# A change to a kernel

A Trainium2 kernel in Tile. Each change is traced through the code before it is run; then its result is given, and at the end why.

## The inputs

From the reference program:

~~~python
D_MODEL = 1024
BATCH = 1
SEQ = 512
DEPTH = 2
N_MIXERS = 2
D_FF = 2816
CONV_WIDTH = 31
DN_HEADS = 8
DN_HEAD_DIM = 128
DN_WIDTH = DN_HEADS * DN_HEAD_DIM
SHORT_CONV = 4
CHUNK = 64
N_CONV_LAYERS = (DEPTH + 1) // 2
N_DN_LAYERS = DEPTH // 2
N_SUB = 3
EPS = 1e-6
FFN_RES_WEIGHT = 0.5
kernel_name = "hybrid_conformer_gated_deltanet_block"
_drawn_inputs = setup_inputs
def setup_inputs(seed: int = 0) -> dict:
    key = jax.random.key(seed)
    ks = iter(jax.random.split(key, 32))
    f32 = jnp.float32
    D, F, W, H = D_MODEL, D_FF, DN_WIDTH, DN_HEADS
    NA, NB = N_CONV_LAYERS, N_DN_LAYERS
    def nrm(shape, fan_in, mult=1.0):
        return jax.random.normal(next(ks), shape, f32) * (mult * fan_in ** -0.5)
    def small(shape, s=0.02):
        return jax.random.normal(next(ks), shape, f32) * s
    x = jax.random.normal(next(ks), (BATCH, SEQ, D), f32)
    c = jax.random.normal(next(ks), (BATCH, D), f32)
    norm_g = 1.0 + small((DEPTH, N_SUB, D))
    w_ada = nrm((DEPTH, D, N_SUB * 3 * D), D, 0.2)
    b_ada = small((DEPTH, N_SUB * 3 * D))
    w_ffn_in = nrm((DEPTH, 2, D, 2 * F), D)
    w_ffn_out = nrm((DEPTH, 2, F, D), F)
    cm_w_glu = nrm((NA, D, 2 * D), D)
    cm_b_glu = small((NA, 2 * D))
    cm_w_dw = nrm((NA, CONV_WIDTH, D), CONV_WIDTH)
    cm_b_dw = small((NA, D))
    cm_ln_g = 1.0 + small((NA, D))
    cm_ln_b = small((NA, D))
    cm_w_pw = nrm((NA, D, D), D)
    cm_b_pw = small((NA, D))
    dn_w_in = nrm((NB, D, 4 * W + 2 * H), D)
    dn_w_sconv = nrm((NB, SHORT_CONV, 3 * W), SHORT_CONV)
    dn_a_log = jnp.log(jax.random.uniform(next(ks), (NB, H), f32, 1.0, 16.0))
    dt = jnp.exp(jax.random.uniform(next(ks), (NB, H), f32, np.log(1e-3), np.log(1e-1)))
    dn_dt_bias = dt + jnp.log(-jnp.expm1(-dt))
    dn_o_g = 1.0 + small((NB, DN_HEAD_DIM))
    dn_w_out = nrm((NB, W, D), W)
    final_g = 1.0 + small((D,))
    return {"x": x, "c": c, "norm_g": norm_g, "w_ada": w_ada, "b_ada": b_ada,
            "w_ffn_in": w_ffn_in, "w_ffn_out": w_ffn_out,
            "cm_w_glu": cm_w_glu, "cm_b_glu": cm_b_glu, "cm_w_dw": cm_w_dw, "cm_b_dw": cm_b_dw,
            "cm_ln_g": cm_ln_g, "cm_ln_b": cm_ln_b, "cm_w_pw": cm_w_pw, "cm_b_pw": cm_b_pw,
            "dn_w_in": dn_w_in, "dn_w_sconv": dn_w_sconv, "dn_a_log": dn_a_log,
            "dn_dt_bias": dn_dt_bias, "dn_o_g": dn_o_g, "dn_w_out": dn_w_out,
            "final_g": final_g}
def setup_inputs(seed=0):
    import zlib
    import numpy as np
    out = dict(_drawn_inputs(seed))
    spreads = {}
    factors = {'cm_b_glu': 4.29,
     'cm_ln_g': 3.774,
     'cm_ln_b': 4.385,
     'dn_o_g': 25.821,
     'final_g': 7.595,
     'cm_b_pw': 4.418}
    for name, (base, spread) in spreads.items():
        noise = np.random.default_rng([zlib.crc32(name.encode()), seed]).standard_normal(out[name].shape)
        drawn = base * np.exp(spread * noise) if base else spread * noise
        out[name] = __import__('jax').numpy.asarray(drawn.astype(out[name].dtype))
    for name, factor in factors.items():
        out[name] = (out[name] * factor).astype(out[name].dtype)
    return out
~~~

## The kernel

This version passes the check below. Parts that the changes do not touch are left out, as marked.

~~~python
from contextlib import ExitStack
import concourse.bass as bass
import concourse.tile as tile
from concourse import mybir
from concourse._compat import with_exitstack
F32 = mybir.dt.float32
F32R = mybir.dt.float32r
BF16 = mybir.dt.bfloat16
AF = mybir.ActivationFunctionType
ALU = mybir.AluOpType
AX = mybir.AxisListType
PSUM = bass.MemoryType.PSUM
P = 128
T = 512
H2 = T // 2
D = 1024
KT = D // P
NG = T // P
FF = 2816
NPAIR = FF // P
NH = NPAIR // 2
HEADS = 8
CH = 64
NCH = T // CH
DEPTH = 2
EPS = 1e-6
TAPS = 31
SHORT = 4
WPRI = 100
# ... lines 30 to 35 stand in the diff
QL = [0,8,8,8,8,8,8,8]
CV = 6
PQ = [3,3]
ENG={mybir.EngineType.PE,mybir.EngineType.Activation,mybir.EngineType.DVE,mybir.EngineType.Pool,mybir.EngineType.SP}
# ... lines 40 to 49 stand in the diff
KQ = KT // 2
LEAD = {(0, 1): 5, (1, 0): 5, (1, 1): 5}
SNW = 7
XP = ((0, 1), (1, 1), (2, 2), (4, 2), (6, 2))
WARM = (4, 7, 4)
NSH = 3
UMB = 5
HALO=8
PH = [(),(),(),(0,1),(2,3),(4,5),(6,7),()]
RS = (5,6)
OS = 3
EK = 2
ER = 7
EH = [1,2,3,3,5,6]
FH = [3,4,5,6]
EN = {(0,1):2,(0,2):3,(1,0):3,(1,1):3,(1,2):3}
# ... lines 66 to 78 left out
_VW = [
# ... lines 80 to 84 left out
    ("b_dwp", 4 * KT),
    ("ln_g", KT),
    ("ln_b", KT),
# ... lines 88 to 107 left out
def trunk_kernel(ctx: ExitStack, tc: tile.TileContext, x_in, c_in, vecs, consts, w_ada, w_st,
# ... lines 109 to 111 left out
    keep = ctx.enter_context(tc.tile_pool(name="keep", bufs=1))
# ... lines 113 to 116 left out
    def nm(s):
        n_name[0] += 1
        return f"{s}_{n_name[0]}"
    def mm_tile():
        return psum.tile([P, T], F32, tag="ps", name=nm("mm"))
    def aux_tile():
        return psum.tile([P, T], F32, tag="ps", name=nm("aux"))
    def scratch(tag, shape=(P, T), dt=F32, bufs=1):
# ... lines 125 to 127 left out
    x = keep.tile([P, KT, T], F32, name="x")
    hh = keep.tile([P, KT, T], F32R, name="hh")
    hl = keep.tile([P, KT, T], F32R, name="hl")
# ... lines 131 to 137 left out
    def V(name, i, n=1):
        return vec[:, VOFF[name] + i: VOFF[name] + i + n]
    ident = cst[:, C_ID:C_ID + P]
    tri = cst[:, C_TRI:C_TRI + P]
    full = slice(0, T)
    halves = (slice(0, H2), slice(H2, T))
# ... lines 144 to 148 left out
    def split_w(raw, nk):
        whi = wp.tile([P, KT, P], F32R, tag="whi", name=nm("whi"))
        wlo = wp.tile([P, KT, P], F32R, tag="wlo", name=nm("wlo"))
        with tc.high_priority(offset=WPRI):
            act.copy(whi[:, :nk, :], raw[:, :nk, :])
            dve.tensor_tensor(wlo[:, :nk, :], raw[:, :nk, :], whi[:, :nk, :].bitcast(F32), ALU.subtract)
# ... lines 155 to 157 left out
    def mm3(ps, w, k, mhi, mlo, first, last):
# ... lines 159 to 161 left out
        pe.matmul(ps, wlo[:, k, :], mhi, start=False, stop=last)
    def proj(src):
        w = src if isinstance(src, tuple) else load_w(src, KT)
        ps = mm_tile()
        for k in range(KT):
            mm3(ps, w, k, hh[:, k, :], hl[:, k, :], k == 0, k == KT - 1)
        return ps
    def head(srcs, evac, group=2, vhi=None, vlo=None, hooks={}, g2=None):
        vhi = hh if vhi is None else vhi
        vlo = hl if vlo is None else vlo
        ws = [s if isinstance(s, tuple) else load_w(s, KT) for s in srcs]
        for i, sl in enumerate(halves):
# ... lines 174 to 176 left out
            for g0 in range(0, len(ws), group):
# ... lines 178 to 183 left out
                evac([ps[m][:, :H2] for m in ms], g0, sl)
    edge = {}
    def high(raw):
        whi = wp.tile([P, KT, P], F32R, tag="whi", name=nm("whi"))
        act.copy(whi, raw)
        return whi
    def rest(raw, whi, eng):
        wlo = wp.tile([P, KT, P], F32R, tag="wlo", name=nm("wlo"))
        eng.tensor_tensor(wlo, raw, whi.bitcast(F32), ALU.subtract)
        return whi, wlo
    def split_pool(raw):
        whi = wp.tile([P, KT, P], F32R, tag="whi", name=nm("whi"))
        wlo = wp.tile([P, KT, P], F32R, tag="wlo", name=nm("wlo"))
        act.copy(whi, raw)
        pool.tensor_tensor(wlo, raw, whi.bitcast(F32), ALU.subtract)
        return whi, wlo
    def tail(src, nkt, mhi, mlo, layer, sub, norm, nxt, feed=None):
        nlayer, nsub, srcs = nxt or (0, 0, [])
        ms = (KT - 2, KT - 1)
        ps = {(m, i): mm_tile()[:, :H2] for m in ms for i in range(2)}
        region = ExitStack()
        if feed:
            ws = {m: feed.take() for m in ms}
            hw = feed.ready
# ... lines 208 to 216 left out
        preload(AF.Sqrt, x[:, KT - 3, :1])
        sts = {}
        def mms(m, i, ks):
            sl = halves[i]
            for k in ks:
                mm3(ps[m, i], ws[m], k, mhi[:, k, sl], mlo[:, k, sl], k == 0, k == KT - 1)
        def res(m, i):
            j = (layer * 3 + sub) * KT + m
            sl = halves[i]
            dve.scalar_tensor_tensor(x[:, m, sl], ps[m, i], gate[:, j:j + 1], x[:, m, sl], ALU.mult, ALU.add)
            sts["sq"] = norm.square(x[:, m, sl], sl)
            return sts["sq"]
        def root(i):
            st = sts[i]
            pt = aux_tile()
            col_sum(pt, norm.t[:, halves[i]], 0)
            act.activation(st, pt[:, :2], AF.Sqrt, bias=eps, scale=1.0 / D)
# ... lines 234 to 240 left out
        def scaled(pb, k, i):
            j = (nlayer * 3 + nsub) * KT + k
            tv[k] = t = box["t"][k % 2][:, :H2]
            dve.scalar_tensor_tensor(t, x[:, k, halves[i]], gain[:, j:j + 1], pb[:, :H2], ALU.mult, ALU.mult)
            act.activation(hh[:, k, halves[i]], t, AF.Identity, bias=mod[:, nlayer, nsub * 24 + k:nsub * 24 + k + 1])
        def low(k, i):
            sl = halves[i]
            dve.scalar_tensor_tensor(hl[:, k, sl], tv[k], mod[:, nlayer, nsub * 24 + k:nsub * 24 + k + 1],
                                     hh[:, k, sl].bitcast(F32), ALU.add, ALU.subtract)
        def head_k(i, k):
            sl = halves[i]
            for m, p in enumerate(hp):
                w = hw[m] if m < 2 else more[m - 2]
                mm3(p[:, sl], w, k, hh[:, k, sl], hl[:, k, sl], k == 0, k == KT - 1)
# ... lines 255 to 264 left out
        def final(i, pb, hooks):
            sl = halves[i]
            for k in range(KT):
                hooks.get(k, lambda: None)()
                dve.scalar_tensor_tensor(x[:, k, sl], x[:, k, sl], V("final_g", k), pb[:, :H2], ALU.mult, ALU.mult)
# ... lines 270 to 273 left out
        sq = res(ms[0], 0)
        mms(ms[1], 0, every)
        norm.accum(sq, halves[0])
        if raws:
            hw.append(rest(raws[0], hi1, dve))
        sq = res(ms[1], 0)
        norm.accum(sq, halves[0])
# ... lines 281 to 284 left out
        sq = res(ms[0], 1)
# ... lines 286 to 289 left out
        if nxt is None:
            norm.accum(sq, halves[1])
            final(0, pb, {FH[0]: lambda: res(ms[1], 1), FH[1]: lambda: norm.accum(sts["sq"], halves[1]),
# ... lines 293 to 299 left out
        def late_res():
            box["sq"] = res(ms[1], 1)
# ... lines 302 to 305 left out
        hooks = {0: [lambda: norm.accum(sq, halves[1])]}
        for k, f in zip(EH, (late_res, lambda: norm.accum(box["sq"], halves[1]),
                             lambda: more.append(split_pool(raws[2])), late_root, lambda: inv_root(1), late_bcast)):
            hooks.setdefault(k, []).append(f)
# ... lines 310 to 313 left out
    def mid(src, nkt, mhi, mlo, evac, ms):
        for m in ms:
            ps = mm_tile()
            k0 = 0
            while k0 < nkt:
# ... lines 319 to 323 left out
            evac(ps, m, full)
    def preload(func, dep):
        n = dep.shape[0]
        act.activation(scratch("dum", (P, 1))[:n], dep, func, bias=eps[:n], scale=0.0)
    def tok_rstd(pt, n, scale, tag):
        st = scratch(tag, (P, n), bufs=2)
        act.activation(st, pt[:, :n], AF.Sqrt, bias=eps, scale=scale)
        dve.reciprocal(st, st)
        return st
    def spread(cols):
        pb = aux_tile()
        for g, c in enumerate(cols):
            pe.matmul(pb[:, g * P:(g + 1) * P], c.to_broadcast([P, P]), ident, start=True, stop=True)
        return pb
    def col_sum(pt, src, col0, step=1):
        for g in range(src.shape[1] // P):
            pe.matmul(pt[:, col0 + g * step:col0 + g * step + 1], src[:, g * P:(g + 1) * P], ones, start=True, stop=True)
    class Norm:
# ... lines 342 to 344 left out
        def add(self, src, sl):
            if self.t is None:
                self.t = scratch("ssum", bufs=1)
            self.accum(self.square(src, sl), sl)
        def square(self, src, sl):
            w = sl.stop - sl.start
            if sl.start not in self.seen:
                self.seen.update((sl.start,) if w < T else (0, H2))
                act.activation(self.t[:, sl], src, AF.Square)
                return None
            sq = scratch("sq", bufs=2)[:, :w]
            act.activation(sq, src, AF.Square)
            return sq
        def accum(self, sq, sl):
            if sq is not None:
                dve.tensor_tensor(self.t[:, sl], self.t[:, sl], sq, ALU.add)
        def rstd(self, sl):
            pt = aux_tile()
# ... lines 363 to 366 left out
    def ada_load():
        if ada["plan"]:
# ... lines 369 to 371 left out
            ada["fly"].append((item, raw))
    def ada_use():
# ... lines 374 to 376 left out
        dve.tensor_tensor_reduce(junk, raw, ada["cs"], 1.0, 0.0, ALU.mult, ALU.add,
# ... lines 378 to 380 left out
    def ada_step(n):
        ada["due"] += n
        while ada["due"] >= 1:
# ... lines 384 to 387 left out
    def ada_drain():
        while ada["plan"]:
            ada_step(1)
        while ada["fly"]:
            ada_use()
    def ada_finish(layer, sub, kind, k, n):
# ... lines 394 to 396 left out
        dve.tensor_tensor(m, m, V("b_ada", layer * 72 + c0, n), ALU.add)
        if kind == 1:
            dve.scalar_tensor_tensor(gain[:, j:j + n], m, 1.0, V("norm_g", j, n), ALU.add, ALU.mult)
# ... lines 400 to 406 left out
    def resid(norm, layer, sub):
        def evac(ps, m, sl):
            j = (layer * 3 + sub) * KT + m
            dve.scalar_tensor_tensor(x[:, m, sl], ps, gate[:, j:j + 1], x[:, m, sl], ALU.mult, ALU.add)
            norm.add(x[:, m, sl], sl)
        return evac
    def plain_resid(layer, sub):
        def evac(ps, m, sl):
            j = (layer * 3 + sub) * KT + m
            dve.scalar_tensor_tensor(x[:, m, sl], ps, gate[:, j:j + 1], x[:, m, sl], ALU.mult, ALU.add)
        return evac
    class Feed:
        def __init__(self, srcs, ready, go):
            self.srcs, self.ready, self.raws = list(srcs), list(ready), []
# ... lines 421 to 424 left out
        def load(self):
            if self.srcs:
                src, nk = self.srcs.pop(0)
                self.raws.append((load_raw(src, abs(nk)), nk))
        def pop(self):
            return self.raws.pop(0)[0]
        def prep(self):
            if self.raws and len(self.ready) < 4 and not self.held():
                self.ready.append(split_w(*self.raws.pop(0)))
                self.load()
        def take(self):
            return self.ready.pop(0)
    def ffn(layer, which, nxt, first=None):
# ... lines 438 to 441 left out
        with tc.tile_pool(name=nm("ffn"), bufs=1) as ap, ExitStack() as ax:
# ... lines 443 to 445 left out
            if pump:
                ada["raw"] = ax.enter_context(tc.tile_pool(name=nm("adar"), bufs=2))
# ... lines 448 to 451 left out
            for n in GROUPS:
                starts.append(j0)
# ... lines 454 to 477 left out
            def glu_a(g):
                box["s"] = s = scratch("sil", bufs=2)
                act.activation(s, g, AF.Silu)
# ... lines 481 to 483 left out
            def glu_c(jj):
                act.copy(ahi[:, jj, :], box["pr"])
            def glu_d(jj):
                dve.tensor_tensor(alo[:, jj, :], box["pr"], ahi[:, jj, :].bitcast(F32), ALU.subtract)
            def sums_h(th, tl):
                def task(k):
                    tf = [scratch("pr", (P, 2, H2), bufs=2) for _ in range(2)]
                    fs = []
                    for c in (k, k + KQ):
                        fs.append(scratch("sq", bufs=2))
                        pool.tensor_tensor(fs[-1], hh[:, c, :].bitcast(F32), hl[:, c, :].bitcast(F32), ALU.add)
                    t1, t2, t3, t4 = (tf[i // 2][:, i % 2, :] for i in range(4))
                    l, r = halves
                    dve.tensor_tensor(t1, fs[0][:, r], fs[0][:, l], ALU.subtract)
                    dve.tensor_tensor(t3, fs[1][:, r], fs[0][:, r], ALU.subtract)
                    dve.tensor_tensor(t2, fs[1][:, r], t1, ALU.subtract)
                    dve.tensor_tensor(t4, fs[1][:, l], t2, ALU.subtract)
                    for i in range(2):
                        c = slice(2 * i, 2 * i + 2)
                        act.copy(th[:, c, k, :], tf[i])
                        dve.tensor_tensor(tl[:, c, k, :], tf[i], th[:, c, k, :].bitcast(F32), ALU.subtract)
                return [lambda k=k: task(k) for k in range(KQ)]
            def sums_w(box):
                st = {}
                def low(dst, src, hi):
                    dve.tensor_tensor(dst, src, hi.bitcast(F32), ALU.subtract)
# ... lines 510 to 517 left out
                def second():
# ... lines 519 to 521 left out
                    act.copy(gh, g)
                    st["s2"] = s2 = raw_s("sq")
                    dve.tensor_tensor(s2, s1, g[:, :KQ, :], ALU.subtract)
# ... lines 525 to 527 left out
                    act.copy(h1[:, 0], s1)
                    act.copy(h1[:, 1], s2)
                    st["gw"] = gh, gl
                def third():
                    g, u, s1, s2, h1 = (st[n] for n in ("g", "u", "s1", "s2", "h1"))
                    st["s3"] = s3 = raw_s("pr")
                    pool.tensor_tensor(s3, g[:, :KQ, :], u[:, :KQ, :], ALU.subtract)
                    uh = wp.tile([P, KT, P], F32R, tag="whi", name=nm("whi"))
                    ul = wp.tile([P, KT, P], F32R, tag="wlo", name=nm("wlo"))
                    act.copy(uh[:, :KQ, :], u[:, KQ:, :])
                    st["s4"] = s4 = raw_s("sq")
                    dve.tensor_tensor(s4, g[:, KQ:, :], s2, ALU.subtract)
# ... lines 540 to 544 left out
                    act.copy(h2[:, 0], s3)
                    act.copy(h2[:, 1], s4)
# ... lines 547 to 564 left out
            def seven(w, th, tl, jj, prep):
                l, r = halves
                lo4, hi4 = slice(0, KQ), slice(KQ, KT)
                def T_(i):
                    return th[:, i], tl[:, i]
                def H_(ks, sl):
                    return hh[:, ks, sl], hl[:, ks, sl]
# ... lines 572 to 586 left out
                act.copy(p1, y)
                prep[1]()
                prod(2, y, T_(1), 1)
                act.copy(p5, e)
                prod(3, Z[:, l], H_(hi4, l), 2)
                act.copy(u2, y)
# ... lines 593 to 596 left out
                act.copy(u3, y)
# ... lines 598 to 608 left out
            for gi, n in enumerate(GROUPS):
                ahi = ap.tile([P, n, T], F32R, tag="ahi", name=nm("ahi"))
                alo = ap.tile([P, n, T], F32R, tag="alo", name=nm("alo"))
# ... lines 612 to 619 left out
                for jj in range(n):
# ... lines 621 to 631 left out
                    else:
                        g = begun.pop(0) if begun else block(KT, hh, hl)
                        step(rate[0])
                        glu_a(g)
                        u = block(KT, hh, hl)
# ... lines 637 to 661 left out
    def conv_module(layer, nxt):
        norm = Norm()
        with tc.tile_pool(name=nm("conv"), bufs=1) as cp, ExitStack() as ctx2:
            y = cp.tile([P, KT, 4, P], F32, name="y")
            bg = scratch("bg", (P, KT))
            j1 = (layer * 3 + 1) * KT
            dve.tensor_tensor(bg, gate[:, j1:j1 + KT], V("b_pw", 0, KT), ALU.mult)
            dd = ctx2.enter_context(tc.tile_pool(name=nm("cdram"), bufs=1, space=bass.MemoryType.DRAM))
            PT = range(KT - NPT, KT)
            us, ups, pacc = {}, {}, {}
            def gate_u(b, a, m, sl):
                s = scratch("sil", bufs=2)[:, :sl.stop - sl.start]
                act.activation(s, b, AF.Sigmoid, bias=V("b_glu", KT + m))
                if m in PT:
                    um = cp.tile([P, 4, P], F32, tag="um", name=nm("um"), bufs=UMB)
                    dve.scalar_tensor_tensor(um.rearrange("p r n -> p n r"), a.rearrange("p (n r) -> p n r", r=4), V("b_glu", m),
                                             s.rearrange("p (n r) -> p n r", r=4), ALU.add, ALU.mult)
                    phase(ups[m][:, :, HALO:], um)
                else:
                    if m not in us:
                        us[m] = cp.tile([P, T], F32, tag="u", name=nm("u"), bufs=UB)
                    dve.scalar_tensor_tensor(us[m][:, sl], a, V("b_glu", m), s, ALU.add, ALU.mult)
            def phase(dst, src):
                xd = dd.tile([P, 4, P], F32, name=nm("xd"))
                nc.sync.dma_start(xd, src)
                nc.sync.dma_start(dst, xd.rearrange("(g c) r n -> (c r) g n", c=32))
            def unphase(dst, src):
# ... lines 689 to 695 stand in the diff
            pool.memset(avg, 1.0 / (P * NMC))
            rmask = cst[:, C_RM:C_RM + 4]
            pool_q = []
            tzq = [(m, g) for m in PT for g in range(4)]
            def tz_load(n=1):
                for _ in range(min(n, len(tzq))):
                    m, g = tzq.pop(0)
                    tzs[m, g] = tz = cp.tile([P, LAGS, P], F32, tag="tz", name=nm("tz"), bufs=NTZ)
                    nc.sync.dma_start(tz, w_tz[(m - PT.start) * 4 + g])
            def pool_run(n):
# ... lines 706 to 716 stand in the diff
                return V("b_dwp", 4 * m, 4).unsqueeze(2).to_broadcast([P, 4, P])
            def grouped(ps):
                return ps.rearrange("p (g n) -> p g n", n=P)
# ... lines 720 to 726 stand in the diff
                lo = max(sl.start, d)
                return us[m][:, lo - d:sl.stop - d], slice(lo - sl.start, sl.stop - sl.start)
            def pool_part(m):
                n = NPF[m]
                for d in range(TAPS - n, TAPS):
                    def task(d=d):
                        src, c = taps_of(m, d, full)
                        if d == TAPS - n:
                            pacc[m] = cp.tile([P, T], F32, tag="pacc", name=nm("pacc"), bufs=PB)
                            pool.memset(pacc[m][:, :d], 0.0)
                            act.mul(pacc[m][:, c], src, wtap(m, d))
                        else:
                            pr = cp.tile([P, T], F32, tag="pr", name=nm("pr"), bufs=3)
                            act.mul(pr[:, c], src, wtap(m, d))
                            pool.tensor_tensor(pacc[m][:, c], pacc[m][:, c], pr[:, c], ALU.add)
                    pool_q.append(task)
            class Chain:
                def __init__(self, m, sl):
                    self.m, self.sl, self.w = m, sl, sl.stop - sl.start
                    self.acc = aux_tile()[:, :self.w]
                    self.todo = list(range(0, TAPS - NPF[m]))
                def step(self):
# ... lines 749 to 754 left out
                    if not self.todo:
                        dve.scalar_tensor_tensor(y[:, m].rearrange("p r n -> p n r"), self.acc.rearrange("p (n r) -> p n r", r=4),
                                                 V("b_dw", m), pacc[m].rearrange("p (n r) -> p n r", r=4), ALU.add, ALU.add)
            chains = []
            def dve_taps(n):
                turn = 0
                while n > 0 and chains:
                    c = chains[turn % min(2, len(chains))]
                    turn += 1
                    c.step()
                    n -= 1
                    if not c.todo:
                        chains.remove(c)
            def x_bias(m):
                act.activation(x[:, m, :], x[:, m, :], AF.Identity, bias=bg[:, m:m + 1])
            def accept(m):
                if m not in PT:
                    pool_part(m)
                    chains.append(Chain(m, full))
            def mul8(w):
                ps = mm_tile()
                for k in range(KT):
                    mm3(ps, w, k, hh[:, k, :], hl[:, k, :], k == 0, k == KT - 1)
                return ps
            for m in PT:
                ups[m] = cp.tile([P, 4, HALO + P], F32, name=nm("up"))
                pool.memset(ups[m][:, :, :HALO], 0.0)
# ... lines 782 to 784 left out
            raws = []
            def fetch():
                if srcs:
                    raws.append(load_raw(srcs.pop(0), KT))
            def prep_w(on_pool=False):
                w = split_pool(raws.pop(0)) if on_pool else split_w(raws.pop(0), KT)
                fetch()
                return w
            for _ in range(3):
                fetch()
            ready = edge["w"][2:]
            accept(0)
            x_bias(0)
            region = ctx2.enter_context(ExitStack())
            region.enter_context(tc.manual_schedule(engines=ENG))
# ... lines 800 to 805 stand in the diff
                ready = [prep_w()]
                tz_load(TZL[m] // 2)
                pool_run(PQ[0])
                dve_taps(QL[m] // 2)
                if m == CV:
                    evac(PT[0])
                ready.append(prep_w(m in PWL))
                tz_load(TZL[m] - TZL[m] // 2)
                pool_run(PQ[1])
                dve_taps(QL[m] - QL[m] // 2)
                x_bias(m)
                gate_u(b, a, m, full)
                accept(m)
            pool_run(len(pool_q))
# ... lines 820 to 827 stand in the diff
                    pe.matmul(tot[a][:, r, j:j + 1], src[:, r, :], ones, start=True, stop=True)
            def square(src, tag, bufs):
                sq = cp.tile([P, T], F32, tag=tag, name=nm("sq"), bufs=bufs).rearrange("p (r n) -> p r n", n=P)
                act.activation(sq, src, AF.Square)
                return sq
            sqs = {}
            def center(m):
                if m in PT:
                    dve.tensor_tensor(ybs[m], ybs[m], m1pb, ALU.subtract)
                    unphase(y[:, m], ybs[m])
                    sqs[m] = square(ybs[m], "u", UB)
                else:
                    dve.tensor_tensor(y[:, m], y[:, m], m1b, ALU.subtract)
# ... lines 841 to 858 stand in the diff
            dve_taps(1)
# ... lines 860 to 907 stand in the diff
                dve.tensor_tensor(d, ident[:, hn[i]].unsqueeze(1).to_broadcast([P, 4, CH]),
                                  v.unsqueeze(2).to_broadcast([P, 4, CH]), ALU.mult)
                b = aux_tile()[:, :H2]
                pe.matmul(b, allone, d.rearrange("p r n -> p (r n)"), start=True, stop=True)
                return b.rearrange("p (r n) -> p r n", n=CH)
            dm = scratch("dm", (P, 4))
            var = scratch("vr", (P, 4))
            dve.tensor_reduce(dm, tot[0], AX.X, ALU.add)
            dve.tensor_scalar(dm, dm, inv, None, ALU.mult)
            nd = scratch("mu", (P, 4), bufs=2)
            dve.scalar_tensor_tensor(nd, dm, -1.0, dm, ALU.mult, ALU.mult)
            dbs = [bcast(dm, 0), None]
            dve.tensor_reduce(var, tot[1], AX.X, ALU.add)
            dve.scalar_tensor_tensor(var, var, inv, nd, ALU.mult, ALU.add)
            dve.tensor_scalar(var, var, 0.0, None, ALU.max)
            act.activation(var, var, AF.Sqrt, bias=eps)
            preload(AF.Silu, var[:, :1])
            rst = scratch("rs4", (P, 4))
            dve.reciprocal(rst, var)
            rbs = [bcast(rst, 0), None]
            def shift_k(i, k):
                dve.tensor_tensor(y[:, k, :, hn[i]], y[:, k, :, hn[i]], dbs[i], ALU.subtract)
            sv = {}
            def norm_k(i, k):
# ... lines 932 to 939 stand in the diff
                for k in range(nsh):
                    shift_k(i, k)
                for k in range(KT):
                    norm_k(i, k)
                    if k + nsh < KT:
                        shift_k(i, k + nsh)
                    if k:
                        low_k(i, k - 1)
                low_k(i, KT - 1)
            apply(0, NSH)
            region.close()
            def second_b():
                dbs[1] = bcast(dm, 1)
                rbs[1] = bcast(rst, 1)
            def second_half():
# ... lines 955 to 959 left out
            def hev(ps, g0, sl):
                for i, p in enumerate(ps):
                    ev(p, g0 + i, sl)
            head(ready, hev, group=4, hooks=hooks, g2=1)
            mid(src, KT, hh, hl, ev, range(4, KT - 2))
            tail(src, KT, hh, hl, layer, 1, norm, nxt)
    def deltanet(layer, nxt):
        NU = HEADS * NG
        norm = Norm()
        with tc.tile_pool(name=nm("dn"), bufs=1) as dp, \
                tc.tile_pool(name=nm("spill"), bufs=1, space=bass.MemoryType.DRAM) as dd:
# ... lines 971 to 986 left out
            xs = dd.tile([P, KT, T], F32, name="xs")
# ... lines 988 to 990 left out
            def tok_tr():
                st["pt"] = pt = aux_tile()
                for g in range(NG):
                    pe.transpose(pt[:, g * 16:(g + 1) * 16], ab[:16, g * P:(g + 1) * P], ident[:16, :16])
            def tok_in():
                act.copy(tok.rearrange("p c h -> p (c h)"), st["pt"][:, :NG * 16])
            def small_gates():
                xa = sm()
                dve.tensor_tensor(xa, tok[:, :, :HEADS],
                                  V("dt_bias", 0, HEADS).unsqueeze(1).to_broadcast([P, NG, HEADS]), ALU.add)
# ... lines 1001 to 1003 left out
                act.activation(ea, V("a_log", 0, HEADS), AF.Exp)
                act.activation(beta.rearrange("p h c -> p c h"), tok[:, :, HEADS:], AF.Exp, scale=-1.0)
                ey = sm()
                act.activation(ey, nx, AF.Exp, scale=-1.0)
# ... lines 1008 to 1029 left out
            def cumulate():
                pg = aux_tile()
                pe.matmul(pg[:, :NU], tri, st["gt"].rearrange("p c h -> p (c h)"), start=True, stop=True)
                dve.tensor_copy(gc.rearrange("p h c -> p c h"), pg[:, :NU].rearrange("p (c h) -> p c h", h=HEADS))
            def decay(h):
                gb = spread([gc[:, h, g:g + 1] for g in range(NG)])
                gv = gb.rearrange("p (c a i) -> p c a i", a=2, i=CH)
                for p in range(2):
                    rows = slice(p * CH, (p + 1) * CH)
                    dve.tensor_tensor(dt[rows, h], gv[rows, :, p, :],
                                      gc[rows, h, :].unsqueeze(2).to_broadcast([CH, NG, CH]), ALU.subtract)
# ... lines 1041 to 1043 left out
            def decay_mask(hg):
                us = slice(hg * 16, hg * 16 + 16)
# ... lines 1046 to 1049 left out
            def decay_exp(hg):
                us = slice(hg * 16, hg * 16 + 16)
# ... lines 1052 to 1055 left out
                act.activation(dav[:, us], dav[:, us], AF.Exp, scale=-1.0)
                act.activation(dtv[:, us], dtv[:, us], AF.Exp)
                hs = slice(hg * 4, hg * 4 + 4)
                act.copy(kds[:, hs], dt[:, hs, :, CH - 1])
# ... lines 1060 to 1062 left out
            def squares(pt, h, acc):
                for g in range(NG):
                    sq = scratch("sqj", (P, P), BF16, bufs=2)
                    act.activation(sq, pt[:, g * P:(g + 1) * P], AF.Square, accum_out=acc[:, h, g:g + 1])
            def rsqrt_cols(dst, src, scale):
                act.activation(dst, src, AF.Sqrt, bias=eps, scale=scale)
                dve.reciprocal(dst, dst)
            def products(h, rhs, dec, dst):
                pk = aux_tile()
# ... lines 1072 to 1084 left out
            def hi(p):
                whi = wp.tile([P, KT, P], F32R, tag="whi", name=nm("whi"))
                wlo = wp.tile([P, KT, P], F32R, tag="wlo", name=nm("wlo"))
                act.copy(whi, raws[p])
                W[p] = whi, wlo
            def lo(p):
                whi, wlo = W[p]
                eng = pool if p in LOP else dve
                eng.tensor_tensor(wlo, raws.pop(p), whi.bitcast(F32), ALU.subtract)
            W.update(enumerate(edge["w"]))
            ps.update(enumerate(edge["ps"]))
            act.copy(ab[:16], ps[0][:16])
# ... lines 1097 to 1103 left out
            def taps_w(p, d):
                g, m = kind(p)
                return V("sconv", ({"q": 0, "k": KT, "v": 2 * KT}[g] + m) * SHORT + SHORT - 1 - d)
# ... lines 1107 to 1109 left out
            def tap(p, d):
                dve.scalar_tensor_tensor(ct[p][:, d:], ps[p][:, :T - d], taps_w(p, d), ct[p][:, d:], ALU.mult, ALU.add)
            def ptap(p, d):
                pr = scratch("sq", bufs=2)
                act.mul(pr[:, d:], ps[p][:, :T - d], taps_w(p, d))
                pool.tensor_tensor(ct[p][:, d:], ct[p][:, d:], pr[:, d:], ALU.add)
            def silu(p):
                g, m = kind(p)
                c = ct.pop(p)
                if g == "q":
                    act.activation(kq[:, m, :, 1:3, :], c.rearrange("p (c a i) -> p c a i", a=2, i=CH), AF.Silu)
                else:
                    kf[p] = scratch("sil", bufs=2)
                    act.activation(kf[p], c, AF.Silu)
            def tr(p):
                g, m = kind(p)
                kx[p] = pt = aux_tile()
# ... lines 1127 to 1129 left out
            def fin(p):
# ... lines 1131 to 1137 left out
                if g == "k":
                    act.copy(kt[:, :, m, :], pt.rearrange("p (c d) -> p c d", d=P))
# ... lines 1140 to 1147 left out
            def k_back(h):
                pt = aux_tile()
# ... lines 1150 to 1164 left out
            def diag(t, q):
                rows = slice(q * 32, (q + 1) * 32)
                c0 = (q % 2) * 32
                return t[rows, :, c0:c0 + 32]
            def blk_copy(q):
                act.copy(tmq[q * 32:(q + 1) * 32], diag(am, q))
# ... lines 1171 to 1176 left out
            def solve_b(j):
                n = 31 - j
                dve.tensor_tensor(tb[:, j + 1:, :j + 1], tb[:, j + 1:, :j + 1], tmp[:, :n, :j + 1], ALU.subtract)
# ... lines 1180 to 1185 left out
            def inv_tasks():
                for q in range(4):
                    inv_q.append((1, lambda q=q: blk_copy(q)))
                inv_q.append((IW, blk_in))
                for j in range(31):
                    inv_q.append((1, lambda j=j: solve_a(j)))
                    inv_q.append((1, lambda j=j: solve_b(j)))
                inv_q.append((IW, blk_out))
                for q in (3, 1, 2, 0):
                    inv_q.append((IW, lambda q=q: blk_place(q)))
                inv_q.append((IW, low_out))
            def inv_run(n):
                while n > 0 and inv_q:
# ... lines 1199 to 1201 left out
            def merge_a(half):
                us = slice(half * 16, half * 16 + 16)
                rm = box["rm"]
                pv = aux_tile()
                for u in range(half * 16, half * 16 + 16):
                    cc = slice((u % 16) * 32, (u % 16) * 32 + 32)
# ... lines 1208 to 1211 left out
                for p in range(2):
                    o = p * CH
                    act.copy(vv[o:o + 32, us, :].rearrange("p u i -> p (u i)"), pv[o:o + 32, :])
            def merge_b(half):
                us = slice(half * 16, half * 16 + 16)
                rm = box["rm"]
                pr = aux_tile()
                for u in range(half * 16, half * 16 + 16):
                    cc = slice((u % 16) * 32, (u % 16) * 32 + 32)
# ... lines 1221 to 1232 left out
            def rq_swap():
                c = st["c"]
                pt = aux_tile()
                pe.matmul(pt[:, :2 * NU], cst[:, C_SW:C_SW + P], c.rearrange("p a h c -> p (a h c)"), start=True, stop=True)
                act.copy(cq.rearrange("p a h c -> p (a h c)"), pt[:, :2 * NU])
# ... lines 1238 to 1244 left out
            def z_fill(n):
                for _ in range(n):
# ... lines 1247 to 1253 left out
                        zst["ps"] = mm_tile()
# ... lines 1255 to 1259 left out
                    mm3(zst["ps"], zst["w"], k, hh[:, k, :], hl[:, k, :], k == 0, k == KT - 1)
                    k += 1
                    if k == KT:
                        act.activation(zt[:, m, :], zst["ps"], AF.Silu)
# ... lines 1264 to 1267 left out
            def step(p, ex):
# ... lines 1269 to 1275 left out
                for k in range(KT):
                    mm3(ps[p], W[p], k, hh[:, k, :], hl[:, k, :], k == 0, k == KT - 1)
# ... lines 1278 to 1302 left out
            def on(p, k, f):
                ex.setdefault(p, {}).setdefault(k, []).append(f)
# ... lines 1305 to 1349 left out
            for i, f in enumerate((merge_a, merge_b)):
# ... lines 1351 to 1380 left out
            lo_r, hi_r = slice(0, CH), slice(CH, P)
            def oslot(s):
                return o0 if s == 0 else vb[:, s - 1]
            def chunk(n):
                p, g = n % 2, n // 2
                rows = slice(p * CH, (p + 1) * CH)
                orow = slice((1 - p) * CH, (2 - p) * CH)
                groups = [range(hg * 4, hg * 4 + 4) for hg in range(2)]
                cols = {h: slice((h % 4) * P, (h % 4 + 1) * P) for h in range(HEADS)}
                pk, r, pv, vn, t, pu = {}, {}, {}, {}, {}, {}
                for i, hs in enumerate(groups):
                    if n > 0:
# ... lines 1393 to 1395 left out
                        r[i] = scratch("sq", bufs=2)
# ... lines 1397 to 1400 left out
                for i, hs in enumerate(groups):
# ... lines 1402 to 1406 left out
                    act.copy(vn[i][rows, :], pv[i][rows, :])
                    z_fill(FZ[1 + i])
                if n < NCH - 1:
                    for i, hs in enumerate(groups):
# ... lines 1411 to 1422 left out
                for i, hs in enumerate(groups):
# ... lines 1424 to 1436 left out
            def o_square(s, rows):
                od = oslot(s)
                n = rows.stop - rows.start
                for h in range(HEADS):
                    sq = scratch("sqj", (P, P), BF16, bufs=2)
                    act.activation(sq[rows, :], od[rows, h, :], AF.Square, accum_out=rms[rows, s, h:h + 1])
            def o_scale(s, rows):
                od = oslot(s)
                n = rows.stop - rows.start
                act.activation(rms[rows, s, :], rms[rows, s, :], AF.Sqrt, bias=eps[rows, :], scale=1.0 / P)
                dve.reciprocal(rms[rows, s, :], rms[rows, s, :])
                pool.tensor_tensor(od[rows], od[rows], rms[rows, s, :].unsqueeze(2).to_broadcast([n, HEADS, P]), ALU.mult)
            fr = slice(0, P)
# ... lines 1450 to 1456 left out
            def post(i, h):
                sl = halves[i]
                pt = aux_tile()
                for c, (s, _) in enumerate(parts[i]):
                    pe.transpose(pt[:, c * P:(c + 1) * P], oslot(s)[:, h, :], ident)
                t = scratch("t", bufs=2)[:, :H2]
                dve.scalar_tensor_tensor(t, pt[:, CH:CH + H2], V("o_g", 0), zt[:, h, sl], ALU.mult, ALU.mult)
                act.copy(ohi[:, h, sl], t)
                dve.tensor_tensor(olo[:, h, sl], t, ohi[:, h, sl].bitcast(F32), ALU.subtract)
# ... lines 1466 to 1473 left out
            ohl = dp.tile([P, 2, KT, T], F32R, name="ohl", tag="b1")
# ... lines 1475 to 1489 left out
            def hev2(ps, g0, sl):
                for i, p in enumerate(ps):
# ... lines 1492 to 1496 left out
    ada["pool"] = ada_ctx.enter_context(tc.tile_pool(name="adap", bufs=2))
    cs = ada["pool"].tile([P, D], F32, name="cs", bufs=1)
    ada["cs"] = cs
# ... lines 1500 to 1509 left out
    preload(AF.Silu, eps)
    wrm = ada["pool"].tile([P, T], BF16, name="wrm", bufs=1)
    pool.memset(wrm, 0.0)
    pcs = [aux_tile() for _ in range(2)]
    pt0, pw = aux_tile(), aux_tile()
# ... lines 1515 to 1518 left out
    act.activation(crow, crow, AF.Silu)
    preload(AF.Sqrt, crow[:, D - 1:])
    for j in range(2):
        pe.matmul(pcs[j], orow, crow[:, j * T:(j + 1) * T], start=True, stop=True)
    warm(1)
    sums = scratch("ssum", bufs=1)
    for k in range(KT):
        if k == 0:
            act.activation(sums, x[:, k, :], AF.Square)
        else:
            sq = scratch(("sq", "t", "sil")[k % 3], bufs=2)
            act.activation(sq, x[:, k, :], AF.Square)
            dve.tensor_tensor(sums, sums, sq, ALU.add)
    col_sum(pt0, sums, 0)
    for j in range(2):
        dve.tensor_copy(cs[:, j * T:(j + 1) * T], pcs[j])
    def begin(f, ap, feed):
# ... lines 1536 to 1552 left out
        def cast(k):
            if k < KT:
                o = (k % 3) * 2 * NW
                ws[k] = whi, wlo = wst[:, o:o + NW], wst[:, o + NW:o + 2 * NW]
                act.copy(whi, raws[k])
        def lower(k):
            if k < KT:
                whi, wlo = ws[k]
                dve.tensor_tensor(wlo, raws[k], whi.bitcast(F32), ALU.subtract)
        def shape(kind, k):
            if k < KT:
# ... lines 1564 to 1566 left out
                dve.tensor_tensor_reduce(junk, adas[kind, k], cs, 1.0, 0.0, ALU.mult, ALU.add, accum_out=m)
                act.activation(m, m, AF.Identity, bias=V("b_ada", c))
                if kind:
                    act.activation(gain[:, k:k + 1], m, AF.Identity, scale=V("norm_g", k), bias=V("norm_g", k))
# ... lines 1571 to 1574 left out
        def high(k):
            g, b = gain[:, k:k + 1], mod[:, 0, k:k + 1]
            act.activation(hh[:, k, :], xn[k], AF.Identity, scale=g, bias=b)
            hf[k] = scratch("sil", bufs=2)
            act.activation(hf[k], xn[k], AF.Identity, scale=g, bias=b)
        def low(k):
            dve.tensor_tensor(hl[:, k, :], hf[k], hh[:, k, :].bitcast(F32), ALU.subtract)
# ... lines 1582 to 1584 left out
        act.activation(st0, pt0[:, :NG], AF.Sqrt, bias=eps, scale=1.0 / D)
# ... lines 1586 to 1592 left out
        ps = [mm_tile() for _ in range(SNW)]
        lower(0)
        for k in range(KT):
# ... lines 1596 to 1609 left out
            for m in range(SNW):
                c = slice(m * P, (m + 1) * P)
                pe.matmul(ps[m], whi[:, c], hh[:, k, :], start=(k == 0), stop=False)
                pe.matmul(ps[m], wlo[:, c], hh[:, k, :], start=False, stop=False)
            for m in range(SNW):
                c = slice(m * P, (m + 1) * P)
                pe.matmul(ps[m], whi[:, c], hl[:, k, :], start=False, stop=(k == KT - 1))
        feed.prep()
        preload(AF.Silu, hh[:, KT - 1, :1].bitcast(F32))
# ... lines 1619 to 1631 left out
def _layout(i):
# ... lines 1633 to 1636 left out
    def cols(a):
        a = np.asarray(a)
        return a.reshape(-1, P).T
# ... lines 1640 to 1642 left out
    parts = {
# ... lines 1644 to 1648 left out
        "b_dwp": np.repeat(f["cm_b_dw"].reshape(4 * KT, 32).T, 4, axis=0),
        "ln_g": cols(f["cm_ln_g"]),
        "ln_b": cols(f["cm_ln_b"]),
# ... lines 1652 to 1676 left out
    wtz = wtz[:, :, -4 * NPT:]
    tz = np.zeros((4 * NPT, 32, 4, LAGS, 32, 4), np.float32)
    for ch in range(32):
        tz[:, ch, :, :, ch] = wtz[ch].transpose(1, 0, 2, 3)
    wtz = tz.reshape(4 * NPT, P, LAGS, P)
# ... lines 1682 to 1689 left out
    return {
        "x_in": f["x"][0].T.reshape(KT, P, T).transpose(1, 0, 2),
# ... lines 1692 to 1704 left out
def kernel(**inputs):
# ... lines 1706 to 1710 left out
    args = [nc.dram_tensor(k, a.shape, mybir.dt.from_np(a.dtype), kind="ExternalInput").ap() for k, a in arrays.items()]
    args.append(nc.dram_tensor("out_0_dram", (2, P, KT, H2), F32, kind="ExternalOutput").ap())
# ... lines 1713 to 1716 left out
    return np.ascontiguousarray(y.transpose(0, 3, 2, 1).reshape(T, D))[None]
~~~

## The check

Each version is built for the chip and then run in the instruction-level simulator with its race detector on. The run must end, and the outputs must be finite and agree with the reference within bounds. A version can fail by a data race, a semaphore race, a deadlock, NaN or inf, wrong values, a read of memory that it has not written, or a refusal by the build. The simulator fills memory that was never written with NaN and refuses most reads of bytes that still belong to an earlier tile. Tile gives a tile its slot at its first write; tiles of one tag take their slots in the order in which the code first writes them, while other ready work may be reordered; a deadlock over slots is found when the kernel is built.

## Change 1, to the kernel above

~~~diff
--- before.py
+++ after.py
@@ -30,6 +30,7 @@
 FZ = [1,1,2,4]
 NPF = [12,12,13,13]
 NPT = 4
+MG = 1
 UB = 4
 PB = 3
 NTZ = 7
@@ -40,10 +41,10 @@
 LAGS=9
 TZL = [0,0,2,2,2,2,0,4]
 PWL = (1, 2, 3, 4, 5)
-SB = ("", "pc", "cy", "ps")
+SB = ("", "", "cy", "pc")
 GROUPS = (7, 7, 8)
 APACE = (2.44, 2.44, 1.96)
-NMC = 3
+NMC = 2
 CT = [3,1]
 ARB = 5
 PAD = {(0, 0): 40, (0, 1): 168, (1, 0): 168, (1, 1): 168}
@@ -689,7 +690,7 @@
                 xd = dd.tile([P, 4, P], F32, name=nm("xd"))
                 nc.sync.dma_start(xd.rearrange("(g c) r n -> (c r) g n", c=32), src)
                 nc.sync.dma_start(dst, xd)
-            tzs, ybs, cps = {}, {}, {}
+            tzs, ybs, cps, pairs = {}, {}, {}, []
             avg = cp.tile([P, P], F32, name="avg")
             allone = cp.tile([P, P], F32, name="allone")
             pool.memset(allone, 1.0)
@@ -706,11 +707,15 @@
                 for _ in range(min(n, len(pool_q))):
                     pool_q.pop(0)()
             def pe_conv(m, before={}, loads=()):
-                cps[m] = ps = aux_tile()
+                pairs.clear()
                 for g in range(4):
                     before.get(g, lambda: None)()
+                    if g == 0 or (g == 2 and m == KT - 1):
+                        ps = aux_tile().rearrange("p (g n) -> p g n", n=P)
+                        pairs.append(ps)
+                    cps[m, g] = ps[:, g]
                     for l in range(LAGS):
-                        pe.matmul(ps[:, g * P:(g + 1) * P], tzs[m, g][:, l, :], ups[m][:, g, HALO - l:HALO - l + P],
+                        pe.matmul(ps[:, g], tzs[m, g][:, l, :], ups[m][:, g, HALO - l:HALO - l + P],
                                   start=(l == 0), stop=(l == LAGS - 1))
                     tz_load(loads[g] if loads else 0)
             def bias_p(m):
@@ -720,7 +725,7 @@
             def evac(m):
                 ybs[m] = cp.tile([P, 4, P], F32, tag="um", name=nm("yb"), bufs=UMB)
                 for g in range(4):
-                    act.activation(ybs[m][:, g, :], grouped(cps[m])[:, g, :], AF.Identity, bias=V("b_dwp", 4 * m + g))
+                    act.activation(ybs[m][:, g, :], cps[m, g], AF.Identity, bias=V("b_dwp", 4 * m + g))
             def wtap(m, d):
                 return V("w_dw", m * TAPS + TAPS - 1 - d)
             def taps_of(m, d, sl):
@@ -800,6 +805,13 @@
             for m in range(1, KT):
                 if m == CV:
                     pe_conv(PT[0])
+                if m == KT - 1:
+                    while any(c.m < NMC for c in chains):
+                        dve_taps(1)
+                    m1 = aux_tile()
+                    m1b = m1.rearrange("p (r n) -> p r n", n=P)
+                    for k in range(NMC):
+                        pe.matmul(m1, avg, y[:, k].rearrange("p r n -> p (r n)"), start=(k == 0), stop=(k == NMC - 1))
                 wb, wa = ready
                 b = begun.pop(0) if begun else mul8(wb)
                 a = begun.pop(0) if begun else mul8(wa)
@@ -820,8 +832,8 @@
             last = KT - 1
             NM = PT.start
             inv = 1.0 / D
-            def p_cols(a, j, src):
-                for g in range(4):
+            def p_cols(a, j, src, gs=range(4)):
+                for g in gs:
                     pe.matmul(tot[a][:, :, j + g], src[:, g, :], rmask, start=True, stop=True)
             def c_cols(a, j, src):
                 for r in range(4):
@@ -841,18 +853,11 @@
                     sqs[m] = square(y[:, m], "pr" if len(sqs) < 3 else "pacc", 3)
             def fold(a, b):
                 pool.tensor_tensor(sqs[a], sqs[a], sqs[b], ALU.add)
-            def means():
-                for k in range(NMC):
-                    pe.matmul(m1, avg, y[:, k].rearrange("p r n -> p (r n)"), start=(k == 0), stop=(k == NMC - 1))
+            def tail_tile(name, tag, bufs):
+                return cp.tile([P, T], F32, tag=tag, name=nm(name), bufs=bufs).rearrange("p (r n) -> p r n", n=P)
+            ready.append(prep_w(True))
+            ready.append(prep_w(True))
             pe_conv(PT[1], loads=(1, 1, 1, 1))
-            while any(c.m < NMC for c in chains):
-                dve_taps(1)
-            ready.append(prep_w(True))
-            m1 = aux_tile()
-            m1b = m1.rearrange("p (r n) -> p r n", n=P)
-            means()
-            evac(PT[1])
-            dve_taps(CT[0])
             m1s = cp.tile([P, 4, P], F32, tag="um", name=nm("m1s"), bufs=UMB)
             m1p = aux_tile()[:, :P]
             dve.tensor_tensor(m1s, m1b, rmask.unsqueeze(2).to_broadcast([P, 4, P]), ALU.mult)
@@ -860,48 +865,52 @@
             dve.tensor_reduce(m1p, m1s.rearrange("p r n -> p n r"), AX.X, ALU.add)
             m1pb = m1p.unsqueeze(1).to_broadcast([P, 4, P])
             tot = [aux_tile()[:, :36].rearrange("p (r j) -> p r j", j=9) for _ in range(2)]
-            for m in (0, 1, 2):
+            for m in range(3):
+                while any(c.m <= m for c in chains):
+                    dve_taps(1)
                 center(m)
-                dve_taps(CT[1])
-            ready.append(prep_w(True))
+                dve_taps(2)
             fold(0, 1)
             fold(0, 2)
             center(PT[0])
-            dve_taps(1)
+            dve_taps(999)
+            center(3)
+            ysum = tail_tile("ysum", "pacc", PB)
+            pool.tensor_tensor(ysum, y[:, 2], y[:, 3], ALU.add)
+            fold(0, 3)
+            bm = tail_tile("bm", "pacc", PB)
+            dve.tensor_tensor(bm, bias_p(last), m1pb, ALU.subtract)
+            evac(PT[1])
             center(PT[1])
             csum = cp.tile([P, 4, P], F32, tag="um", name=nm("csum"), bufs=UMB)
             pool.tensor_tensor(csum, ybs[PT[0]], ybs[PT[1]], ALU.add)
             fold(PT[0], PT[1])
-            if NPT == 4:
-                pe_conv(PT[2])
-                evac(PT[2])
-            bm = cp.tile([P, T], F32, tag="pacc", name=nm("bm"), bufs=PB).rearrange("p (r n) -> p r n", n=P)
-            for m in range(3, NM):
-                while any(c.m <= m for c in chains):
-                    dve_taps(1)
-                center(m)
-                fold(0, m)
-            if NPT == 4:
-                center(PT[2])
-                pool.tensor_tensor(csum, csum, ybs[PT[2]], ALU.add)
-                fold(PT[0], PT[2])
-            dve.tensor_tensor(bm, bias_p(last), m1pb, ALU.subtract)
-            preload(AF.Sqrt, ybs[PT[NPT - 2]][:, 0, :1])
-            sums = {"cy": lambda: c_cols(0, 8, y[:, NM - 1]), "cs": lambda: c_cols(1, 8, sqs[0]),
-                    "pc": lambda: p_cols(0, 0, csum), "ps": lambda: p_cols(1, 0, sqs[PT[0]])}
-            pe_conv(last, {g: sums[n] for g, n in enumerate(SB) if n})
+            pe_conv(PT[2])
+            evac(PT[2])
+            center(PT[2])
+            pool.tensor_tensor(csum, csum, ybs[PT[2]], ALU.add)
+            fold(PT[0], PT[2])
+            preload(AF.Sqrt, ybs[PT[2]][:, 0, :1])
             ybs[last] = cp.tile([P, 4, P], F32, tag="um", name=nm("yb"), bufs=UMB)
-            dve.tensor_tensor(ybs[last], grouped(cps[last]), bm, ALU.add)
+            sqs[last] = tail_tile("sq", "u", UB)
+            def last_pair(h):
+                g = slice(2 * h, 2 * h + 2)
+                dve.tensor_tensor(ybs[last][:, g], pairs[h][:, g], bm[:, g], ALU.add)
+                act.activation(sqs[last][:, g], ybs[last][:, g], AF.Square)
+            def first_sums():
+                last_pair(0)
+                c_cols(0, 8, ysum)
+            def second_sums():
+                p_cols(0, 4, ybs[last], (0, 1))
+                p_cols(1, 4, sqs[last], (0, 1))
+                c_cols(1, 8, sqs[0])
+                p_cols(0, 0, csum)
+                p_cols(1, 0, sqs[PT[0]])
+            pe_conv(last, {2: first_sums, 3: second_sums})
+            last_pair(1)
             unphase(y[:, last], ybs[last])
-            sq = square(ybs[last], "u", UB)
-            for n in ("cy", "pc"):
-                if n not in SB:
-                    sums[n]()
-            p_cols(0, 4, ybs[last])
-            for n in ("ps", "cs"):
-                if n not in SB:
-                    sums[n]()
-            p_cols(1, 4, sq)
+            p_cols(0, 4, ybs[last], (2, 3))
+            p_cols(1, 4, sqs[last], (2, 3))
             hn = (slice(0, CH), slice(CH, P))
             def bcast(v, i):
                 d = cp.tile([P, 4, CH], F32, tag="bd", name=nm("bd"), bufs=2)
@@ -932,8 +941,11 @@
                 t = scratch("t", bufs=2)[:, :H2]
                 dve.tensor_tensor(t.rearrange("p (n r) -> p r n", r=4), y[:, k, :, hn[i]], rbs[i], ALU.mult)
                 sv[i, k] = s = scratch("sil", bufs=2)[:, :H2]
+                if k == 0:
+                    act.activation(hh[:, k, halves[i]], t, AF.Silu, scale=V("ln_g", k), bias=V("ln_b", k))
                 act.activation(s, t, AF.Silu, scale=V("ln_g", k), bias=V("ln_b", k))
-                act.copy(hh[:, k, halves[i]], s)
+                if k:
+                    act.copy(hh[:, k, halves[i]], s)
             def low_k(i, k):
                 dve.tensor_tensor(hl[:, k, halves[i]], sv[i, k], hh[:, k, halves[i]].bitcast(F32), ALU.subtract)
             def apply(i, nsh):
~~~

### Trace

**Step 1. Hunks in order.**
- Constants: `MG = 1` is new; `SB` changes; `NMC` goes 3 to 2.
- Dictionary line: `pairs` list added.
- `pe_conv`: one PSUM bank viewed `[P,4,128]`, a second bank at g=2 when m=7; `cps` keyed by (m, g).
- `evac`: reads `cps[m, g]`.
- Loop at m=7: `m1` allocated and filled with two `avg` matmuls before `mul8`.
- `p_cols`: gains `gs`.
- After the loop: `means` is removed, `tail_tile` added, both `prep_w(True)` moved before `pe_conv(PT[1])`, and `evac(PT[1])` moved later.
- Middle block: new order of centers; `ysum`, `bm` (tag pacc), `sqs[last]` (tag u), split final sums into `tot`.
- `norm_k`: for k=0, Silu goes straight into `hh`.

**Step 2. Constants.** PT is 4..7, NM is 4. `SB` has no user left in the replaced block and `MG` none in the printed lines. `avg` is `1.0 / (P * NMC)` = 1/256, matching the two accumulated tiles, with `start=(k == 0), stop=(k == 1)`.

**Step 3. Are y[0] and y[1] finished when `m1` reads them at m=7?** Chain lengths are 31−NPF: 19, 19, 18, 18.
- m=1: eight steps on chain 0, 11 left.
- m=2: 7 and 15 left. m=3: 3 and 11.
- m=4, first four: 1 and 9. The second four finish chain 0, then turns 1, 2, 3 pick chains 2, 1, 2: chain 1 has 8, chain 2 has 16.
- m=5: 4 and 12.
- m=6: 2 and 10; then chain 1, chain 2, chain 1 (done), chain 3: chain 2 has 9, chain 3 has 17.

So the `while any(c.m < NMC ...)` loop runs zero trips, and y[0], y[1] were written by the final `scalar_tensor_tensor` of those chains. Their pool parts: six tasks a trip, pacc[0] complete in m=2, pacc[1] in m=4. The producers stand before the read in program order, so Tile adds the PE wait on DVE.

**Step 4. PSUM banks.** At m=7 the live banks are chain accs 2 and 3, `m1`, `b`, `a`: five of eight. After the loop, with `evac(PT[1])` delayed: accs 2 and 3, `m1`, conv bank of 5, `m1p`: five. `tot` gets its banks only at the first matmul into each, `tot[0]` in `first_sums` and `tot[1]` in `second_sums`. During `pe_conv(last)`: `m1p` at most, `pairs[0]`, `tot[0]`, `pairs[1]`, `tot[1]`: five. The pool's `bufs` is in a left-out line, but the geometry gives eight banks and the counts stay small; the first `head` block alone holds seven in `ps`.

**Step 5. Groups inside a bank.** Each g issues nine matmuls, `start=(l == 0)`. The Trainium skill's PSUM page says a first matmul clears written-bits of the whole bank, not data. Earlier g groups in that bank have finished accumulating, so nothing adds to them afterwards. `c_cols` and `p_cols` between groups go to `tot` banks, each a single start-and-stop matmul.

**Step 6. Can `last_pair(0)` collide with the PE writing g=2?** `first_sums` runs before `aux_tile()` at g=2, so `pairs` holds one entry and DVE reads bank 0 while PE moves to a different tile. The bank split closes this. `pairs[1]` exists by `last_pair(1)`, and its columns 2 and 3 are the ones written, since `cps[m, g] = ps[:, g]` uses the global g.

**Step 7. Is every column of `tot` written?** Nine j per r. `tot[0]`: j=8 from `ysum`, 4 and 5 then 6 and 7 from `ybs[last]`, 0..3 from `csum`. `tot[1]`: 4, 5, 8, 0..3, then 6, 7. All are covered before `tensor_reduce(dm, tot[0]...)`.

**Step 8. Arithmetic.** Subtracting the mean of tiles 0 and 1 makes their sum zero, so the remaining sum is y2+y3 (`ysum`, after `center(2)` and `center(3)`), `csum` over 4, 5, 6, and `ybs[last]`. Squares: `sqs[0]` folds 1, 2, 3; `sqs[4]` folds 5 and 6; `sqs[7]` alone. Variance is mean square minus dm², as before. `bm` is bias minus `m1pb`, so `ybs[last]` is centred.

**Step 9. Does chain 2 finish before `center(2)`?** After m=7: 5 and 13 left. `dve_taps(2)` twice leaves 3 and 11, then the `while` at m=2 takes three single steps on chain 2. `dve_taps(999)` drains chain 3, which precedes `center(3)`.

**Step 10. SBUF slots.**
- pr (3): squares 0, 1, 2, after all `pool_run`.
- pacc (3): `len(sqs)` is 4 at `center(3)`, so its square takes pacc; with `ysum` and `bm` that is exactly three, and pacc[3] died in `dve_taps(999)`.
- u (4): squares 4, 5, 6, 7 replace us[0..3], all finished.
- um (5): order um4, um5, yb4, um6, um7, m1s, yb5, csum, yb6, yb7. The late set yb4, yb5, csum, yb6, yb7 is five.

**Step 11. Could the sync queue lock?** tz tiles: eight loaded through m=5, four at m=7, four in `pe_conv(PT[1])`, on seven slots. Tile 12 waits for `pe_conv(5)` group 0, and tile 16 for `pe_conv(6)` group 0. `pe_conv(6)` needs `ups[6]`, phased in m=6, ahead of tile 16; its bank is free by step 4. The `unphase` DMAs queued behind tile 16 gate nothing that `pe_conv(6)` needs. For the moved `prep_w` calls, with three raws prefetched, their raws were fetched in m=6 and at the first prep of m=7, ahead of tiles 9 to 12. Four `ready` pairs still reach `head`; the loop already held `wb`, `wa` plus two.

**Step 12. Operands.** `last_pair`, `center`, `bm` and `m1s` each take one PSUM input. Pool work is on SBUF only. `ysum`, `bm`, `sqs[last]` are `[P,4,128]` throughout.

**Step 13. `norm_k`.** For k=0, ACT writes Silu into F32R `hh`, then the same Silu into `s`; `low_k` subtracts `hh` from `s`, both from the same `t`, scale and bias. The split remains exact, and both writes precede the read.

**Step 14. Forecast.** No fault survives. The riskiest new access is `last_pair(0)` reading conv results while the PE continues; `if g == 0 or (g == 2 and m == KT - 1)` puts the next groups in another bank. A slot limit in unseen lines is the residual risk. The version is expected to pass.

Verdict before the run: it passes the check (chance of passing: 88 in 100).

### Result

The version passed the check.

## Why change 1 passed

A near version read memory that it had not written, or went out of bounds:

~~~text
RuntimeError: Attempt to read data for sbuf tensor y_3323 (id: 580) accessed memory that's potentially conflicting with
  - crow_85 (line 1512, id: 17)
~~~

From that version to this one:

~~~diff
--- before.py
+++ after.py
@@ -692,6 +692,4 @@
                 nc.sync.dma_start(dst, xd)
             tzs, ybs, cps, pairs = {}, {}, {}, []
-            m1 = aux_tile()
-            m1b = m1.rearrange("p (r n) -> p r n", n=P)
             avg = cp.tile([P, P], F32, name="avg")
             allone = cp.tile([P, P], F32, name="allone")
@@ -811,4 +809,6 @@
                     while any(c.m < NMC for c in chains):
                         dve_taps(1)
+                    m1 = aux_tile()
+                    m1b = m1.rearrange("p (r n) -> p r n", n=P)
                     for k in range(NMC):
                         pe.matmul(m1, avg, y[:, k].rearrange("p r n -> p (r n)"), start=(k == 0), stop=(k == NMC - 1))
@@ -867,4 +867,6 @@
             tot = [aux_tile()[:, :36].rearrange("p (r j) -> p r j", j=9) for _ in range(2)]
             for m in range(3):
+                while any(c.m <= m for c in chains):
+                    dve_taps(1)
                 center(m)
                 dve_taps(2)
~~~

The easiest place to break is `center(2)`, which does `dve.tensor_tensor(y[:, m], y[:, m], m1b, ALU.subtract)`. `y[:, 2]` is first written only when chain 2 runs out of taps: `if not self.todo:` then the store into `y[:, m]`.

The order of the code decides it, at one tap per `step()` as its `todo` list suggests. Chain 2 has 18 taps (31 minus 13). It stands at 5 left after the loop, with chain 3 at 13. The unchanged `dve_taps(1)` just before `dve.tensor_reduce(m1p, ...)` takes one tap of chain 2, which leaves 4 and 13. Each `dve_taps(2)` after `center(0)` and `center(1)` gives one tap to each chain, so 2 and 11 remain. `while any(c.m <= m for c in chains): dve_taps(1)` then takes those two taps and emits the store ahead of the read. Tile orders the pair by program order.

The near version lacks those two lines, so `center(2)` is issued with two taps owing. The message fits: a read of `y_3323` hits bytes that still belong to `crow_85`, because that part of `y` had not been written. The message does not name the instruction; `center(2)` is the one read that the added lines can change, because chains 0 and 1 are already drained at `m == KT - 1`.

The other hunks only move `m1 = aux_tile()`. A tile takes its slot at its first write, which is the same matmul in both versions.

`center(3)` is protected separately, by `dve_taps(999)` just before it.

The trace in hindsight. Step 9 decided it, and its conclusion holds, but its count is false after "5 and 13 left": it misses the unchanged `dve_taps(1)` after the loop, so 4 and 13 become 2 and 11, and the `while` takes two single taps on chain 2, not three. Step 3's counts recount correctly. Step 14 ranked `last_pair(0)` as riskiest; the near run points to step 9 instead.

Step 4 has one false phrase, "the first `head` block alone holds seven in `ps`": the seven tiles come from `ps = [mm_tile() for _ in range(SNW)]` in `begin`. The verdict does not need it.

Steps 3 and 9 assume one tap per `step()`, whose body is left out. Step 4's slot count rests on a left-out pool line, and step 11 on left-out loaders. The pass settles the build's slot and deadlock doubts and the simulated numbers, not the chip.

To carry over. When a reordering moves a read ahead of work drained in counted portions, count the portions left at that read and find the line that forces the final store to be emitted first.
